# A change to a kernel

A Trainium2 kernel in Tile for eight cores. Each change is traced through the code before it is run; then its result is given, and at the end why.

## The inputs

From the reference program:

~~~python
D_MODEL = 1024
BATCH = 1
SEQ = 1024
DEPTH = 1
FOX_HEADS = 8
FOX_HEAD_DIM = 64
FOX_WIDTH = FOX_HEADS * FOX_HEAD_DIM
Q_BLOCK = 128
GLA_HEADS = 4
GLA_KEY_DIM = 64
GLA_VAL_DIM = 128
GLA_K_WIDTH = GLA_HEADS * GLA_KEY_DIM
GLA_V_WIDTH = GLA_HEADS * GLA_VAL_DIM
GLA_GATE_RANK = 16
GLA_TAU = 16.0
GLA_CHUNK = 64
POOL_WINDOWS = (2, 4, 8, 16)
POOL_GROUPS = len(POOL_WINDOWS)
POOL_GROUP_DIM = 128
POOL_WIDTH = POOL_GROUPS * POOL_GROUP_DIM
N_BRANCHES = 3
RMS_EPS = 1e-6
IN_SPLITS = (FOX_WIDTH, FOX_WIDTH, FOX_WIDTH, FOX_HEADS,
             GLA_K_WIDTH, GLA_K_WIDTH, GLA_V_WIDTH, GLA_GATE_RANK,
             POOL_WIDTH,
             FOX_WIDTH, GLA_V_WIDTH, POOL_WIDTH,
             N_BRANCHES * D_MODEL)
IN_WIDTH = sum(IN_SPLITS)
kernel_name = 'hybrid_fox_gla_pool_gated_block'
_drawn_inputs = setup_float32
def setup_float32(seed: int = 0) -> dict:
    key = jax.random.key(0)
    ks = jax.random.split(key, 18)
    f32 = jnp.float32
    def nrm(k, shape, std):
        return jax.random.normal(k, shape, f32) * std
    return {
        'x': nrm(ks[0], (BATCH, SEQ, D_MODEL), 1.0),
        'c': nrm(ks[1], (BATCH, D_MODEL), 1.0),
        'w_ada': nrm(ks[2], (DEPTH, D_MODEL, 3 * D_MODEL), 0.5 * D_MODEL ** -0.5),
        'b_ada': nrm(ks[3], (DEPTH, 3 * D_MODEL), 0.01),
        'g_pre': 1.0 + nrm(ks[4], (DEPTH, D_MODEL), 0.1),
        'g_post': 1.0 + nrm(ks[5], (DEPTH, D_MODEL), 0.1),
        'w_in': nrm(ks[6], (DEPTH, D_MODEL, IN_WIDTH), D_MODEL ** -0.5),
        'b_forget': 2.0 + nrm(ks[7], (DEPTH, FOX_HEADS), 0.5),
        'w_gla_gate': nrm(ks[8], (DEPTH, GLA_GATE_RANK, GLA_K_WIDTH), GLA_GATE_RANK ** -0.5),
        'b_gla_gate': nrm(ks[9], (DEPTH, GLA_K_WIDTH), 0.1),
        'g_gla_norm': 1.0 + nrm(ks[10], (DEPTH, GLA_V_WIDTH), 0.1),
        'w_pool': nrm(ks[11], (DEPTH, POOL_GROUPS, POOL_GROUP_DIM, POOL_GROUP_DIM), POOL_GROUP_DIM ** -0.5),
        'pool_scale': 1.0 + nrm(ks[12], (DEPTH, POOL_WIDTH), 0.1),
        'w_br_fox': nrm(ks[13], (DEPTH, FOX_WIDTH, D_MODEL), FOX_WIDTH ** -0.5),
        'w_br_gla': nrm(ks[14], (DEPTH, GLA_V_WIDTH, D_MODEL), GLA_V_WIDTH ** -0.5),
        'w_br_pool': nrm(ks[15], (DEPTH, POOL_WIDTH, D_MODEL), POOL_WIDTH ** -0.5),
        'w_out': nrm(ks[16], (DEPTH, D_MODEL, D_MODEL), D_MODEL ** -0.5),
    }
def setup_float32(seed=0):
    import zlib
    import numpy as np
    out = dict(_drawn_inputs(seed))
    spreads = {}
    factors = {'b_ada': 4.411, 'b_gla_gate': 5.77, 'g_gla_norm': 2.82, 'pool_scale': 3.156}
    for name, (base, spread) in spreads.items():
        noise = np.random.default_rng([zlib.crc32(name.encode()), seed]).standard_normal(out[name].shape)
        drawn = base * np.exp(spread * noise) if base else spread * noise
        out[name] = jnp.asarray(drawn.astype(out[name].dtype))
    for name, factor in factors.items():
        out[name] = (out[name] * factor).astype(out[name].dtype)
    return out
def setup_inputs():
    return {k: jnp.asarray(v).astype(jnp.bfloat16) for k, v in setup_float32(0).items()}
~~~

## The kernel

This version passes the check below. Lines that stand in the diff are not repeated here, as marked.

~~~python
import numpy as np
import ml_dtypes
# ... lines 3 to 8 stand in the diff
ALU = mybir.AluOpType
AX = mybir.AxisListType
GROUPS = [list(range(8))]
HEAD = ("core_a", "core_b")
ALLAX = ("core_a", "core_b", "hbm")
O_FQ, O_FK, O_FV, O_FF = 0, 512, 1024, 1536
O_GQ, O_GK, O_GV, O_LR = 1544, 1800, 2056, 2568
O_PU = 2584
O_ZF, O_ZG, O_ZP = 3096, 3608, 4120
O_M = 4632
def input_shard_spec():
    return {
        "w_ada": (None, None, ALLAX),
        "b_ada": (None, ALLAX),
        "b_forget": (None, ALLAX),
        "w_gla_gate": (None, None, HEAD),
        "b_gla_gate": (None, HEAD),
        "g_gla_norm": (None, ALLAX),
        "w_pool": (None, HEAD, None, "hbm"),
        "pool_scale": (None, ALLAX),
    }
def _consts():
    idx = np.arange(128)
    ident = np.eye(128, dtype=np.float32)
    mask_s = np.where(idx[None, :] > idx[:, None], -1e30, 0.0)
    mask_t = mask_s.T
    tri = (idx[:, None] <= idx[None, :]).astype(np.float32)
    ones = np.ones((128, 128), np.float32)
    sel = np.zeros((128, 3, 128), np.float32)
    for k, r in enumerate((5, 6, 7)):
        sel[r, k, :] = 1.0
    cb = np.concatenate([ident, mask_s, mask_t, tri, ones, sel.reshape(128, 384)], axis=1)
    cf = np.concatenate([tri, ones, ident[:, :8]], axis=1)
    bands = np.zeros((4, 128, 2, 144), np.float32)
    for g, w in enumerate((2, 4, 8, 16)):
        tp = idx[:, None]
        t = np.arange(144)[None, :]
        win = ((t - w < tp) & (tp <= t)).astype(np.float32)
        eye = (tp == t).astype(np.float32)
        bands[g, :, 0] = win / np.minimum(t + 1, w) - eye
        bands[g, :, 1] = win / w - eye
    b16 = ml_dtypes.bfloat16
    return cb.astype(b16), cf.astype(np.float32), bands.reshape(4 * 128, 288).astype(b16)
def kernel(tc, ins, outs):
    nc = tc.nc
    out = outs[0]
    x, w_in = ins["x"], ins["w_in"]
    cb_np, cf_np, band_np = _consts()
    cb_d = nc.inline_tensor(cb_np, name="cb_const")
    cf_d = nc.inline_tensor(cf_np, name="cf_const")
    band_d = nc.inline_tensor(band_np, name="band_const")
    pid = nc.partition_id()
    head = pid // 2
# ... lines 62 to 73 stand in the diff
        bada = cp.tile([128, 3], BF, name="bada")
        cb = cp.tile([128, 8 * 128], BF, name="cb")
        ident = cp.tile([128, 128], BF, name="ident")
        cf = cp.tile([128, 264], F32, name="cf")
        band = cp.tile([128, 2, 144], BF, name="band")
        gpre = cp.tile([128, 8], BF, name="gpre")
        bfor = cp.tile([128, 1], BF, name="bfor")
        bgla = cp.tile([128, 1], BF, name="bgla")
        ggla = cp.tile([128, 1], BF, name="ggla")
        pscale = cp.tile([64, 1], BF, name="pscale")
        wgate = cp.tile([128, 128], BF, name="wgate")
        wpool = cp.tile([128, 64], BF, name="wpool")
        ident = ident[:]
        mask_s = cb[:, 128:256]
        mask_t = cb[:, 256:384]
        tri = cb[:, 384:512]
        ones = cb[:, 512:640]
        CT = 464
        CN = 321
        wh = cp.tile([128, 8, CT], BF, name="wh")
        wn = cp.tile([128, 8, CN], BF, name="wn")
        hT = cp.tile([128, 8, 1024], BF, name="hT")
        hT_own = cp.tile([128, 8, 128], BF, name="hT_own")
        nat = cp.tile([128, 8, 384], BF, name="nat")
        wbr = cp.tile([128, 3, 4, 1024], BF, name="wbr")
        oga = [cp.tile([128, 4, 128], BF, name=f"oga{b}") for b in range(3)]
        macc = cp.tile([128, 8, 128], BF, name="macc")
        wmp = st.enter_context(tc.sbuf_pool(name="wmp", bufs=3, reuse_waits="tile"))
        wp = st.enter_context(tc.sbuf_pool(name="work", bufs=1, reuse_waits="tile"))
        def f4(name):
            return wp.tile([128, 1024], F32, name=name, tag="f4", bufs=4)
        def tmp(name):
            return wp.tile([128, 1024], BF, name=name, tag="tmp", bufs=3)
        def big16(name):
            return wmp.tile([128, 8, 1024], BF, name=name, tag="big16")
        xs = big16("xs")
        wada = wp.tile([128, 8, 384], BF, name="wada", tag="ada")
        nc.scalar.preload_act_table_set("natural_log_exp_and_others")
        nc.scalar.dma_start(out=c_col[:], in_=ins["c"][0, :].rearrange("(k p) -> p k", p=128), allow_slow_non_contiguous=True)
        nc.sync.dma_start(out=wada[:], in_=ins["w_ada"][0].rearrange("(k p) c -> p k c", p=128))
        nc.scalar.dma_start(out=ident, in_=cb_d[:, 0:128])
        nc.scalar.dma_start(out=bada[:], in_=ins["b_ada"][0, :].rearrange("(s p) -> p s", p=128), allow_slow_non_contiguous=True)
        def load_x(i):
            nc.sync.dma_start(out=xs[:, i, :], in_=x[0, i * 128:(i + 1) * 128, :])
        def wcols(dst, off, n):
            nc.sync.dma_start(
                out=dst,
                in_=w_in[0, :, bass.ds(off, n)].rearrange("(k p) c -> p k c", p=128),
                allow_slow_non_contiguous=True,
            )
        for i in range(4):
            load_x(i)
        nc.sync.dma_start(out=gpre[:], in_=ins["g_pre"][0, :].rearrange("(k p) -> p k", p=128), allow_slow_non_contiguous=True)
        wcols(wh[:, :, 128:192], O_ZP + pid * 64, 64)
        wcols(wh[:, :, 192:208], O_LR, 16)
        wcols(wn[:, :, 320:321], O_FF + pid, 1)
        wcols(wn[:, :, 256:320], O_FV + pid * 64, 64)
        wcols(wn[:, :, 128:192], O_GV + head * 128 + (64 - half * 64), 64)
        wcols(wn[:, :, 192:256], O_GV + pid * 64, 64)
        wcols(wn[:, :, 0:128], O_PU + head * 128, 128)
        for i in range(4, 8):
            load_x(i)
        nc.sync.dma_start(out=bgla[0:64, :], in_=ins["b_gla_gate"][0, :].unsqueeze(1))
        nc.sync.dma_start(out=bgla[64:128, :], in_=ins["b_gla_gate"][0, :].unsqueeze(1))
        nc.sync.dma_start(out=wgate[64:80, 0:64], in_=ins["w_gla_gate"][0])
        nc.sync.dma_start(out=wgate[64:80, 64:128], in_=ins["w_gla_gate"][0])
        nc.sync.dma_start(out=bfor[:], in_=ins["b_forget"][:, :].to_broadcast([128, 1]))
        wcols(wh[:, :, 208:272], O_FQ + pid * 64, 64)
        wcols(wh[:, :, 272:336], O_FK + pid * 64, 64)
        nc.sync.dma_start(out=cf[:], in_=cf_d[:])
        wcols(wh[:, :, 336:400], O_ZF + pid * 64, 64)
        wcols(wh[:, :, 400:464], O_ZG + pid * 64, 64)
        nc.sync.dma_start(out=cb[:], in_=cb_d[:])
        wcols(wh[:, :, 0:64], O_GQ + head * 64, 64)
        wcols(wh[:, :, 64:128], O_GK + head * 64, 64)
        nc.sync.dma_start(out=band[:], in_=band_d[bass.ds(head * 128, 128), :].rearrange("p (a b) -> p a b", a=2))
        nc.sync.dma_start(out=wpool[:], in_=ins["w_pool"][0, 0])
        nc.sync.dma_start(out=ggla[64:128, :], in_=ins["g_gla_norm"][0, :].unsqueeze(1))
        nc.sync.dma_start(out=pscale[:], in_=ins["pool_scale"][0, :].unsqueeze(1))
        wms = {}
        def load_wm(b):
            wms[b] = big16("wm")
            c0 = O_M + (2, 1, 0)[b] * 1024
            for k in range(0, 8, 4):
                nc.sync.dma_start(out=wms[b][:, k:k + 4, :], in_=w_in[0, k * 128:(k + 4) * 128, c0:c0 + 1024].rearrange("(k p) c -> p k c", p=128))
        def load_wbr(b):
            nc.sync.dma_start(out=wbr[:, b], in_=ins[("w_br_pool", "w_br_gla", "w_br_fox")[b]][0].rearrange("(p j) d -> p j d", j=4))
        for b in range(3):
            load_wm(b)
        for b in range(3):
            load_wbr(b)
        gpost = wp.tile([128, 1024], BF, name="gpost")
        x_own = wp.tile([128, 1024], BF, name="x_own")
        nc.sync.dma_start(out=gpost[:], in_=ins["g_post"][:, :].to_broadcast([128, 1024]))
        nc.sync.dma_start(out=x_own[:], in_=x[0, bass.ds(pid * 128, 128), :])
        e_c = cp.tile([128, 8], F32, name="e_c")
        r_c = cp.tile([128, 8], F32, name="r_c")
        sc = cp.tile([128, 8], BF, name="sc")
        mcol = cp.tile([128, 3], F32, name="mcol")
        modc = cp.tile([128, 8, 3], F32, name="modc")
        acol = cp.tile([128, 8], F32, name="acol")
        ssq = cp.tile([128, 8], F32, name="ssq")
        rstd = cp.tile([128, 8], F32, name="rstd")
        lnt = cp.tile([128, 8], F32, name="lnt")
        eps = cp.tile([128, 1], F32, name="eps")
        nc.gpsimd.memset(eps[:], 1e-6)
        modf = modc[:].rearrange("p r s -> p (r s)")
        ET = mybir.EngineType
        with tc.manual_schedule(engines={ET.Activation, ET.DVE}):
            nc.scalar.activation(e_c[:], c_col[:], ACTF.Exp, scale=-1.0)
            nc.vector.tensor_scalar(e_c[:], e_c[:], 1.0, None, ALU.add)
            nc.vector.reciprocal(r_c[:], e_c[:])
            nc.vector.tensor_tensor(sc[:], r_c[:], c_col[:], ALU.mult)
            pts = {}
            xn = {}
            def sumsq(i, eng):
                junk = f4("junk")
                if eng is nc.scalar:
                    nc.scalar.activation(junk[:], xs[:, i, :], ACTF.Square, accum_out=ssq[:, i:i + 1])
                else:
                    eng.scalar_tensor_tensor(junk[:], xs[:, i, :], 1.0, xs[:, i, :], ALU.mult, ALU.mult, accum_out=ssq[:, i:i + 1])
            def stat(g):
                sl = slice(2 * g, 2 * g + 2)
                nc.scalar.activation(lnt[:, sl], ssq[:, sl], ACTF.Ln, scale=1.0 / 1024, bias=eps[:])
                nc.scalar.activation(rstd[:, sl], lnt[:, sl], ACTF.Exp, scale=-0.5)
            def norm(i, eng):
# ... lines 200 to 214 stand in the diff
                    if k % 4 == 3:
                        nc.scalar.activation(hs, hs, ACTF.Identity, scale=acol[:, k:k + 1], bias=modf[:, k:k + 1])
                    else:
                        nc.vector.tensor_scalar(hs, hs, acol[:, k:k + 1], modf[:, k:k + 1], ALU.mult, ALU.add)
            V, A = nc.vector, nc.scalar
            qa = wp.tile([128, 1024], BF, name="qa")
            ka = wp.tile([128, 1024], BF, name="ka")
            ff = cp.tile([128, 8], F32, name="ff")
            sgn = cp.tile([128, 1], F32, name="sgn")
            zer = cp.tile([128, 8], F32, name="zer")
            lfx = cp.tile([128, 8], F32, name="lfx")
            gsc = cp.tile([128, 1], F32, name="gsc")
            eps4 = cp.tile([128, 1], F32, name="eps4")
            bglaf = cp.tile([128, 1], F32, name="bglaf")
# ... lines 229 to 238 stand in the diff
            with tc.collective(replica_groups=GROUPS, shared_outs=[modc[:]], sems=1) as cc:
                (recv,) = cc.sems
                inc = cc.remote_dma_broadcast_einops(modc[:], mcol[:], remote_sem=recv, repeat="R p f -> S p R f")
                cc.wait_inc(recv, inc, acquire=[modc[:]])
            G = nc.gpsimd
            G.memset(qa[64:96, :], 0.0)
            G.memset(qa[64:66, :], 1.0)
            G.memset(ka[64:96, :], 0.0)
            G.memset(ka[96:97, :], 1.0)
            G.memset(nat[:, :, 320:384], 1.0)
            G.memset(sgn[0:64, :], -1.0 / 16)
# ... lines 250 to 262 stand in the diff
            norm(0, V)
            norm(1, V)
            trans(0)
            trans(1)
            stat(1)
            norm(2, V)
            norm(3, V)
            trans(2)
            trans(3)
            evac(0, V)
            evac(1, A)
            evac(2, V)
# ... lines 275 to 289 stand in the diff
                    col = (q * 4 + e) * 128
# ... lines 291 to 303 stand in the diff
            norm(5, V)
            trans(4)
            trans(5)
            stat(3)
            norm(6, V)
# ... lines 309 to 349 stand in the diff
            nc.tensor.matmul(p_f[:, 0:8], cf[:, 0:128], lf[:], start=True, stop=False)
            nc.tensor.matmul(p_f[:, 0:8], cf[:, 128:256], lfx[:], start=False, stop=True)
# ... lines 352 to 370 stand in the diff
            mid = cum[0:64, :, 63]
            V.tensor_copy(dif[:, 0, 0:1], cum[0:64, 0, 127:128])
            V.tensor_tensor(dif[:, 0, 1:8], cum[0:64, 1:8, 127], cum[0:64, 0:7, 127], ALU.subtract)
# ... lines 374 to 456 stand in the diff
            og_f = wp.tile([64, 1024], BF, name="og_f")
# ... lines 458 to 535 stand in the diff
                        dt = q * 4 + e
# ... lines 537 to 566 stand in the diff
~~~

## The check

Each version is built for the chip and then run in the instruction-level simulator with its race detector on. The run must end, and the outputs must be finite and agree with the reference within bounds. A version can fail by a data race, a semaphore race, a deadlock, NaN or inf, wrong values, a read of memory that it has not written, or a refusal by the build. The simulator fills memory that was never written with NaN and refuses most reads of bytes that still belong to an earlier tile. Tile gives a tile its slot at its first write; tiles of one tag take their slots in the order in which the code first writes them, while other ready work may be reordered; a deadlock over slots is found when the kernel is built.

## Change 1, to the kernel above

~~~diff
--- before.py
+++ after.py
@@ -3,6 +3,8 @@
 from contextlib import ExitStack
 import concourse.bass as bass
 from concourse import mybir
+from concourse.libnrt import get_dma_mask_from_physical
+from concourse.replica_groups import PhysicalAddress, logical_to_physical_core_id
 BF = mybir.dt.bfloat16
 F32 = mybir.dt.float32
 ACTF = mybir.ActivationFunctionType
@@ -62,12 +64,9 @@
     half = pid % 2
     with (
         tc.sbuf_pool(name="const", bufs=1) as cp,
-        tc.psum_pool(name="pbig", bufs=3) as pbig,
-        tc.psum_pool(name="psm", bufs=2) as psm,
+        tc.psum_pool(name="psm", bufs=8) as psm,
         ExitStack() as st,
     ):
-        def big():
-            return pbig.tile([128, 1024], F32, name="big")
         def small():
             return psm.tile([128, 512], F32, name="small")
         c_col = cp.tile([128, 8], BF, name="c_col")
@@ -200,15 +199,15 @@
                 xn[i] = wp.tile([128, 1024], BF, name="xn", tag="xn", bufs=4)
                 eng.tensor_scalar(xn[i][:], xs[:, i, :], rstd[:, i:i + 1], None, ALU.mult)
             def trans(i):
-                pts[i] = psm.tile([128, 8, 128], BF, name="small") if i % 2 and i < 4 else pbig.tile([128, 16, 128], BF, name="big")
+                pts[i] = psm.tile([128, 8, 128], BF, name="small")
                 for k in range(8):
                     nc.tensor.transpose(pts[i][:, k, :], xn[i][:, k * 128:(k + 1) * 128], ident)
             def evac(i, eng):
                 dst = hT[:, :, i * 128:(i + 1) * 128]
                 if eng is nc.scalar:
-                    nc.scalar.copy(dst, pts[i][:, 0:8, :])
+                    nc.scalar.copy(dst, pts[i][:])
                 else:
-                    eng.tensor_copy(dst, pts[i][:, 0:8, :])
+                    eng.tensor_copy(dst, pts[i][:])
             def modulate(h):
                 for k in range(8):
                     hs = hT[:, k, h * 512:(h + 1) * 512]
@@ -229,10 +228,12 @@
             nbgla = cp.tile([128, 1], F32, name="nbgla")
             bforf = cp.tile([128, 1], F32, name="bforf")
             pscf = cp.tile([64, 1], F32, name="pscf")
-            psm_mod = big()
+            psm_mod = small()
             for s in range(3):
                 for k in range(8):
                     nc.tensor.matmul(psm_mod[:, s:s + 1], wada[:, k, s * 128:(s + 1) * 128], sc[:, k:k + 1], start=(k == 0), stop=(k == 7))
+            for k in range(8):
+                nc.tensor.matmul(small()[:, 0:384], wada[:, k, 0:128], wada[:, k, :], start=True, stop=True)
             sumsq(0, A)
             sumsq(1, V)
             nc.vector.tensor_tensor(mcol[:], psm_mod[:, 0:3], bada[:], ALU.add)
@@ -250,13 +251,12 @@
             G.memset(sgn[64:128, :], 1.0 / 16)
             G.memset(zer[:], 0.0)
             G.memset(lfx[:], 0.0)
-            G.memset(gsc[0:64, :], 0.5)
             G.memset(eps4[:], 4e-6)
             G.tensor_copy(bglaf[:], bgla[:])
             G.tensor_scalar(nbgla[:], bgla[:], -1.0, None, ALU.mult)
             G.tensor_copy(bforf[:], bfor[:])
-            G.tensor_scalar(pscf[:], pscale[:], 0.5, None, ALU.mult)
-            G.tensor_scalar(gsc[64:128, :], ggla[64:128, :], 0.5, None, ALU.mult)
+            G.tensor_copy(pscf[:], pscale[:])
+            G.tensor_copy(gsc[64:128, :], ggla[64:128, :])
             stat(0)
             sumsq(2, A)
             sumsq(3, V)
@@ -275,15 +275,20 @@
             evac(3, A)
             nc.vector.scalar_tensor_tensor(acol[:], modf[:, 8:16], 1.0, gpre[:], ALU.add, ALU.mult)
             modulate(0)
-            def proj_h(ps, c0, c1, h):
+            def proj(c0, c1, h):
+                ps = small()
                 for k in range(8):
-                    nc.tensor.matmul(ps[0:c1 - c0, h * 512:(h + 1) * 512], wh[:, k, c0:c1], hT[:, k, h * 512:(h + 1) * 512], start=(k == 0), stop=(k == 7))
+                    nc.tensor.matmul(ps[0:c1 - c0, :], wh[:, k, c0:c1], hT[:, k, h * 512:(h + 1) * 512], start=(k == 0), stop=(k == 7))
+                return ps
             def nat_block(t):
                 ps = small()
                 for k in range(8):
                     nc.tensor.matmul(ps[:, 0:321], hT[:, k, t * 128:(t + 1) * 128], wn[:, k, :], start=(k == 0), stop=(k == 7))
-                V.tensor_copy(ff[:, t:t + 1], ps[:, 320:321])
                 A.copy(nat[:, t, 0:320], ps[:, 0:320])
+                if t < 6:
+                    V.tensor_copy(ff[:, t:t + 1], ps[:, 320:321])
+                else:
+                    A.copy(ff[:, t:t + 1], ps[:, 320:321])
             def filler(b, q):
                 ps = small()
                 for e in range(4):
@@ -291,13 +296,12 @@
                     for k in range(8):
                         nc.tensor.matmul(ps[:, e * 128:(e + 1) * 128], wms[b][:, k, col:col + 128], hT_own[:, k, :], start=(k == 0), stop=(k == 7))
                 V.tensor_copy(tg[:, b, q * 4:(q + 1) * 4, :], ps[:].rearrange("p (a b) -> p a b", a=4))
-            p_zl = big()
             glr = wp.tile([128, 1024], BF, name="glr")
-            proj_h(p_zl, 128, 208, 0)
+            p_zl = proj(128, 208, 0)
             sumsq(4, A)
             sumsq(5, V)
             stat(2)
-            A.copy(glr[0:80, 0:512], p_zl[0:80, 0:512])
+            A.copy(glr[0:80, 0:512], p_zl[0:80, :])
             sumsq(6, A)
             sumsq(7, V)
             norm(4, V)
@@ -309,41 +313,42 @@
             norm(7, V)
             trans(6)
             trans(7)
-            nat_block(0)
             evac(4, V)
             evac(5, A)
-            nat_block(1)
+            nat_block(0)
             evac(6, V)
             evac(7, A)
+            nat_block(1)
             modulate(1)
             nat_block(2)
             nat_block(3)
-            proj_h(p_zl, 128, 208, 1)
-            A.copy(glr[0:80, 512:1024], p_zl[0:80, 512:1024])
-            p_gl = big()
-            for h in range(2):
-                nc.tensor.matmul(p_gl[:, h * 512:(h + 1) * 512], wgate[64:80, :], glr[64:80, h * 512:(h + 1) * 512], start=True, stop=True)
+            p_zl = proj(128, 208, 1)
+            A.copy(glr[0:80, 512:1024], p_zl[0:80, :])
             ga = f4("ga")
             gm = f4("gm")
-            A.activation(ga[:], p_gl[:], ACTF.Abs, bias=bglaf[:])
-            A.activation(gm[:], p_gl[:], ACTF.Relu, scale=-1.0, bias=nbgla[:])
+            for h in range(2):
+                hs = slice(h * 512, (h + 1) * 512)
+                p_gl = small()
+                nc.tensor.matmul(p_gl[:], wgate[64:80, :], glr[64:80, hs], start=True, stop=True)
+                A.activation(ga[:, hs], p_gl[:], ACTF.Abs, bias=bglaf[:])
+                A.activation(gm[:, hs], p_gl[:], ACTF.Relu, scale=-1.0, bias=nbgla[:])
             V.tensor_copy(hT_own[:], hT[:, :, bass.ds(pid * 128, 128)])
             nat_block(4)
             A.activation(ga[:], ga[:], ACTF.Exp, scale=-1.0)
             nat_block(5)
             A.activation(ga[:], ga[:], ACTF.Ln, bias=1.0)
-            nat_block(6)
-            nat_block(7)
             cum = f4("cum")[:].rearrange("p (a b) -> p a b", a=8)
             cumf = cum.rearrange("p a b -> p (a b)")
             V.tensor_tensor_scan(cumf, gm[:], ga[:], 0.0, ALU.add, ALU.add)
+            nat_block(6)
+            nat_block(7)
             fa = cp.tile([128, 8], F32, name="fa")
             fm = cp.tile([128, 8], F32, name="fm")
             lf = cp.tile([128, 8], F32, name="lf")
             A.activation(fa[:], ff[:], ACTF.Abs, bias=bforf[:])
-            V.tensor_scalar(fm[:], ff[:], bforf[:], 0.0, ALU.add, ALU.min)
             A.activation(fa[:], fa[:], ACTF.Exp, scale=-1.0)
             A.activation(fa[:], fa[:], ACTF.Ln, bias=1.0)
+            V.tensor_scalar(fm[:], ff[:], bforf[:], 0.0, ALU.add, ALU.min)
             V.tensor_tensor(lf[:], fm[:], fa[:], ALU.subtract)
             V.tensor_tensor_scan(lfx[:, 1:8], lf[:, 0:7], zer[:, 0:7], 0.0, ALU.add, ALU.add)
             p_f = small()
@@ -352,19 +357,53 @@
             hl = cp.tile([128, 8, 2], BF, name="hl")
             V.tensor_scalar(hl[:, :, 0], p_f[:, 0:8], -1.0, None, ALU.mult)
             V.scalar_tensor_tensor(hl[:, :, 1], p_f[:, 0:8], -1.0, hl[:, :, 0], ALU.mult, ALU.subtract)
-            p_fqk = big()
-            proj_h(p_fqk, 208, 336, 0)
-            proj_h(p_fqk, 208, 336, 1)
-            p_hl = big()
-            for i in range(8):
-                nc.tensor.matmul(p_hl[0:2, i * 128:(i + 1) * 128], hl[:, i, :], ident, start=True, stop=True)
-            A.copy(ka[64:66, :], p_hl[0:2, :])
-            A.mul(qa[0:64, :], p_fqk[0:64, :], 0.125)
-            A.copy(ka[0:64, :], p_fqk[64:128, :])
+            for h in range(2):
+                hs = slice(h * 512, (h + 1) * 512)
+                p_fqk = proj(208, 336, h)
+                A.mul(qa[0:64, hs], p_fqk[0:64, :], 0.125)
+                A.copy(ka[0:64, hs], p_fqk[64:128, :])
+            for h in range(2):
+                p_hl = small()
+                for i in range(4):
+                    nc.tensor.matmul(p_hl[0:2, i * 128:(i + 1) * 128], hl[:, 4 * h + i, :], ident, start=True, stop=True)
+                A.copy(ka[64:66, h * 512:(h + 1) * 512], p_hl[0:2, :])
             rel = f4("rel")[:].rearrange("p (a b) -> p a b", a=8)
             V.tensor_tensor(rel, cum, cum[:, :, 63:64].to_broadcast([128, 8, 128]), ALU.subtract)
             relf = rel.rearrange("p a b -> p (a b)")
+            nm = cp.tile([128, 8], BF, name="nm")
+            nm2 = cp.tile([128, 4, 2], F32, name="nm2")
+            def s_pass(i):
+                w = (i + 1) * 128
+                for hh, h in enumerate(range(0, w, 512)):
+                    ps = small()
+                    e = min(w, h + 512)
+                    diag = e == w
+                    nc.tensor.matmul(ps[:, 0:e - h], qa[0:66, i * 128:(i + 1) * 128], ka[0:66, h:e], start=True, stop=not diag, skip_group_check=True)
+                    if diag:
+                        nc.tensor.matmul(ps[:, w - 128 - h:w - h], ident, mask_s, start=False, stop=True, skip_group_check=True)
+                    dst = nm[:, i:i + 1] if i < 4 else nm2[:, i - 4, hh:hh + 1]
+                    V.tensor_reduce(dst, ps[:, 0:e - h], AX.X, ALU.max, negate=True)
+            def nm_row(h):
+                p_nm = small()
+                for i in range(4):
+                    nc.tensor.matmul(p_nm[0:1, i * 128:(i + 1) * 128], nm[:, 4 * h + i:4 * h + i + 1], ident, start=True, stop=True)
+                A.copy(qa[96:97, h * 512:(h + 1) * 512], p_nm[0:1, :])
+            pT = [wp.tile([128, 1024 - j * 128], BF, name=f"pT{j}") for j in range(8)]
+            def st_pass(j, h):
+                lo = j * 128
+                a, e = max(lo, h * 512), (h + 1) * 512
+                ps = small()
+                diag = a == lo
+                nc.tensor.matmul(ps[:, 0:e - a], ka[0:97, lo:lo + 128], qa[0:97, a:e], start=True, stop=not diag, skip_group_check=True)
+                if diag:
+                    nc.tensor.matmul(ps[:, 0:128], ident, mask_t, start=False, stop=True, skip_group_check=True)
+                A.activation(pT[j][:, a - lo:e - lo], ps[:, 0:e - a], ACTF.Exp)
+            for i in range(4):
+                s_pass(i)
             V.tensor_scalar(relf, relf, -1280.0, 1280.0, ALU.max, ALU.min)
+            A.activation(relf, relf, ACTF.Exp, scale=sgn[:])
+            nm_row(0)
+            p_qk = [proj(0, 128, h) for h in range(2)]
             dif = cp.tile([64, 3, 8], F32, name="dif")
             dec = cp.tile([64, 3, 8], F32, name="dec")
             last = cum[0:64, :, 127]
@@ -374,83 +413,53 @@
             V.tensor_tensor(dif[:, 1, :], last, mid, ALU.subtract)
             V.tensor_copy(dif[:, 2, 0:1], cum[0:64, 0, 63:64])
             V.tensor_tensor(dif[:, 2, 1:8], cum[0:64, 1:8, 63], cum[0:64, 0:7, 127], ALU.subtract)
-            A.activation(relf, relf, ACTF.Exp, scale=sgn[:])
             A.activation(dec[:], dif[:], ACTF.Exp, scale=-1.0 / 16)
-            A.preload_act_table_set("exp_and_others")
-            nm = cp.tile([128, 8], BF, name="nm")
-            def s_pass(i):
-                w = (i + 1) * 128
-                ps = small() if i < 4 else big()
-                for h in range(0, w, 512):
-                    e = min(w, h + 512)
-                    diag = e == w
-                    nc.tensor.matmul(ps[:, h:e], qa[0:66, i * 128:(i + 1) * 128], ka[0:66, h:e], start=True, stop=not diag, skip_group_check=True)
-                    if diag:
-                        nc.tensor.matmul(ps[:, w - 128:w], ident, mask_s, start=False, stop=True, skip_group_check=True)
-                V.tensor_reduce(nm[:, i:i + 1], ps[:, 0:w], AX.X, ALU.max, negate=True)
-            p_z = big()
-            proj_h(p_z, 336, 464, 0)
-            proj_h(p_z, 336, 464, 1)
-            thz = f4("thz")
-            thp = f4("thp")
-            szp = wp.tile([64, 1024], BF, name="szp")
-            sz = wp.tile([128, 1024], BF, name="sz")
-            tg = wp.tile([128, 3, 8, 128], BF, name="tg", tag="ada")
-            for i in range(4):
-                s_pass(i)
-            A.activation(thz[:], p_z[:], ACTF.Tanh, scale=0.5)
-            V.scalar_tensor_tensor(sz[:], thz[:], 1.0, p_z[:], ALU.add, ALU.mult)
-            A.activation(thp[0:64, :], glr[0:64, :], ACTF.Tanh, scale=0.5)
             for i in range(4, 8):
                 s_pass(i)
-            p_qk = big()
-            proj_h(p_qk, 0, 128, 0)
-            proj_h(p_qk, 0, 128, 1)
-            p_nm = big()
-            for i in range(8):
-                nc.tensor.matmul(p_nm[0:1, i * 128:(i + 1) * 128], nm[:, i:i + 1], ident, start=True, stop=True)
-            A.copy(qa[96:97, :], p_nm[0:1, :])
+            V.tensor_tensor(nm[:, 4:8], nm2[:, :, 0], nm2[:, :, 1], ALU.min)
+            for j in range(4):
+                st_pass(j, 0)
+            nm_row(1)
+            tg = wp.tile([128, 3, 8, 128], BF, name="tg", tag="ada")
+            dT = tmp("dT")
+            for h in range(2):
+                p_d = small()
+                for i in range(4 * h, 4 * h + 4):
+                    o = (i % 4) * 128
+                    nc.tensor.matmul(p_d[:, o:o + 128], nat[:, i, 0:128], band[:, min(i, 1), 0:128], start=(o == 0), stop=True, skip_group_check=True)
+                    if i:
+                        nc.tensor.matmul(p_d[:, o:o + 16], nat[:, i - 1, 0:128], band[:, min(i - 1, 1), 128:144], start=False, stop=True, skip_group_check=True)
+                A.copy(dT[:, h * 512:(h + 1) * 512], p_d[:])
             qq = wp.tile([64, 1024], BF, name="qq")
             kk = wp.tile([64, 1024], BF, name="kk")
-            V.scalar_tensor_tensor(qq[:], p_qk[0:64, :], 0.125, relf[0:64, :], ALU.mult, ALU.mult)
-            V.tensor_tensor(kk[:], p_qk[64:128, :], relf[64:128, :], ALU.mult)
-            V.tensor_scalar(sz[:], sz[:], gsc[:], None, ALU.mult)
-            pT = [wp.tile([128, 1024 - j * 128], BF, name=f"pT{j}") for j in range(8)]
-            def st_pass(j):
-                lo = j * 128
-                base = 0 if j < 4 else 512
-                ps = big() if j < 4 else small()
-                first = True
-                for h in range(2):
-                    a, e = max(lo, h * 512), (h + 1) * 512
-                    if a >= e:
-                        continue
-                    nc.tensor.matmul(ps[:, a - base:e - base], ka[0:97, lo:lo + 128], qa[0:97, a:e], start=True, stop=not first, skip_group_check=True)
-                    if first:
-                        nc.tensor.matmul(ps[:, lo - base:lo - base + 128], ident, mask_t, start=False, stop=True, skip_group_check=True)
-                    first = False
-                A.activation(pT[j][:], ps[:, lo - base:1024 - base], ACTF.Exp)
-            filler(0, 0)
+            for h in range(2):
+                hs = slice(h * 512, (h + 1) * 512)
+                V.tensor_tensor(kk[:, hs], p_qk[h][64:128, :], relf[64:128, hs], ALU.mult)
+                V.scalar_tensor_tensor(qq[:, hs], p_qk[h][0:64, :], 0.125, relf[0:64, hs], ALU.mult, ALU.mult)
+            for j in range(8):
+                st_pass(j, 1)
             p_kt = psm.tile([128, 8, 64], BF, name="small")
             for c in range(8):
                 nc.tensor.transpose(p_kt[:, c, :], kk[:, c * 128:(c + 1) * 128], cb[0:64, 0:64])
             kkn = wp.tile([128, 8, 64], BF, name="kkn")
             V.tensor_copy(kkn[:], p_kt[:])
-            for j in range(4):
-                st_pass(j)
-            p_u = big()
-            for c in range(8):
-                nc.tensor.matmul(p_u[0:64, c * 128:(c + 1) * 128], kkn[:, c, :], nat[:, c, 128:256], start=True, stop=True)
             ub = f4("ub")[0:64, :].rearrange("p (a b) -> p a b", a=8)
-            V.tensor_tensor(ub, p_u[0:64, :].rearrange("p (a b) -> p a b", a=8), dec[:, 1, :].unsqueeze(2).to_broadcast([64, 8, 128]), ALU.mult)
-            for j in range(4, 8):
-                st_pass(j)
+            scm = tmp("scm")[:].rearrange("p (a b) -> p a b", a=8)
+            for h in range(2):
+                cs = slice(4 * h, 4 * h + 4)
+                p_u = small()
+                for c in range(4 * h, 4 * h + 4):
+                    nc.tensor.matmul(p_u[0:64, (c % 4) * 128:(c % 4 + 1) * 128], kkn[:, c, :], nat[:, c, 128:256], start=True, stop=True)
+                V.tensor_tensor(ub[:, cs, :], p_u[0:64, :].rearrange("p (a b) -> p a b", a=4), dec[:, 1, cs].unsqueeze(2).to_broadcast([64, 4, 128]), ALU.mult)
+                p_sc = small()
+                for c in range(4 * h, 4 * h + 4):
+                    nc.tensor.matmul(p_sc[:, (c % 4) * 128:(c % 4 + 1) * 128], kk[:, c * 128:(c + 1) * 128], qq[:, c * 128:(c + 1) * 128], start=True, stop=True)
+                V.tensor_tensor(scm[:, cs, :], p_sc[:].rearrange("p (a b) -> p a b", a=4), tri.unsqueeze(1).to_broadcast([128, 4, 128]), ALU.mult)
+            filler(0, 0)
             for c in range(1, 7):
                 V.scalar_tensor_tensor(ub[:, c, :], ub[:, c - 1, :], dec[:, 0, c:c + 1], ub[:, c, :], ALU.mult, ALU.add)
             sb = wp.tile([64, 7, 128], BF, name="sb")
             V.tensor_tensor(sb[:], ub[:, 0:7, :], dec[:, 2, 1:8].unsqueeze(2).to_broadcast([64, 7, 128]), ALU.mult)
-            A.preload_act_table_set("natural_log_exp_and_others")
-            p_pv = big()
             rl = f4("rl")
             rl0 = f4("rl0")[0:64, :]
             ft1 = tmp("ft1")[0:64, :]
@@ -458,78 +467,89 @@
             def pv(h):
                 js = range(4 * h + 4)
                 hs = slice(h * 512, (h + 1) * 512)
+                p_pv = small()
                 for j in js:
                     a, e = max(j * 128, h * 512), (h + 1) * 512
-                    nc.tensor.matmul(p_pv[:, a:e], nat[:, j, 256:384], pT[j][:, a - j * 128:e - j * 128], start=(j == 0), stop=(j == js[-1]), skip_group_check=True)
-                A.activation(rl[64:128, hs], p_pv[64:128, hs], ACTF.Ln)
+                    nc.tensor.matmul(p_pv[:, a - h * 512:], nat[:, j, 256:384], pT[j][:, a - j * 128:e - j * 128], start=(j == 0), stop=(j == js[-1]), skip_group_check=True)
+                A.activation(rl[64:128, hs], p_pv[64:128, :], ACTF.Ln)
                 A.activation(rl0[:, hs], rl[64:128, hs], ACTF.Exp, scale=-1.0)
-                V.tensor_tensor(ft1[:, hs], p_pv[0:64, hs], rl0[:, hs], ALU.mult)
-                V.tensor_tensor(og_f[:, hs], ft1[:, hs], sz[0:64, hs], ALU.mult)
+                V.tensor_tensor(ft1[:, hs], p_pv[0:64, :], rl0[:, hs], ALU.mult)
             def exchange(b, src):
                 with tc.collective(replica_groups=GROUPS, shared_outs=[oga[b][:]], sems=1) as cc:
                     (recv,) = cc.sems
                     inc = cc.remote_dma_broadcast_einops(
                         oga[b][:], src, remote_sem=recv, rearrange="R (p j) (S t) -> S (R p) j t", sizes={"j": 4, "t": 128})
                     cc.wait_inc(recv, inc, acquire=[oga[b][:]])
-            p_sc = big()
-            for c in range(8):
-                nc.tensor.matmul(p_sc[:, c * 128:(c + 1) * 128], kk[:, c * 128:(c + 1) * 128], qq[:, c * 128:(c + 1) * 128], start=True, stop=True)
-            scm = tmp("scm")[:].rearrange("p (a b) -> p a b", a=8)
-            V.tensor_tensor(scm, p_sc[:].rearrange("p (a b) -> p a b", a=8), tri.unsqueeze(1).to_broadcast([128, 8, 128]), ALU.mult)
             pv(0)
+            op_s = tmp("op_s")[0:64, :]
+            for h in range(2):
+                hs = slice(h * 512, (h + 1) * 512)
+                p_o = small()
+                nc.tensor.matmul(p_o[0:64, :], wpool[:], dT[:, hs], start=True, stop=True)
+                A.activation(op_s[:, hs], p_o[0:64, :], ACTF.Identity, scale=pscf[:])
+            osq = tmp("osq")
+            grs = f4("grs")
+            gt1 = tmp("gt1")
+            p_ogs = []
+            for h in range(2):
+                hs = slice(h * 512, (h + 1) * 512)
+                p_og = small()
+                p_ogs.append(p_og)
+                for c in range(4 * h, 4 * h + 4):
+                    o = (c % 4) * 128
+                    nc.tensor.matmul(p_og[:, o:o + 128], nat[:, c, 128:256], scm[:, c, :], start=(o == 0), stop=False, skip_group_check=True)
+                for c in range(max(1, 4 * h), 4 * h + 4):
+                    o = (c % 4) * 128
+                    nc.tensor.matmul(p_og[:, o:o + 128], sb[:, c - 1, :], qq[:, c * 128:(c + 1) * 128], start=False, stop=True, skip_group_check=True)
+                A.activation(osq[:, hs], p_og[:], ACTF.Square)
+            filler(0, 1)
             pv(1)
+            for h in range(2):
+                hs = slice(h * 512, (h + 1) * 512)
+                p_ss = small()
+                nc.tensor.matmul(p_ss[:], ones, osq[:, hs], start=True, stop=True)
+                A.activation(grs[64:128, hs], p_ss[64:128, :], ACTF.Ln, scale=1.0 / 128, bias=eps[64:128, :])
+            A.activation(grs[64:128, :], grs[64:128, :], ACTF.Exp, scale=-0.5)
+            for h in range(2):
+                hs = slice(h * 512, (h + 1) * 512)
+                V.tensor_tensor(gt1[64:128, hs], p_ogs[h][64:128, :], grs[64:128, hs], ALU.mult)
+            szp = wp.tile([64, 1024], BF, name="szp")
+            sz = wp.tile([128, 1024], BF, name="sz")
+            for h in range(2):
+                hs = slice(h * 512, (h + 1) * 512)
+                p_z = proj(336, 464, h)
+                A.activation(sz[:, hs], p_z[:], ACTF.Silu)
+            A.activation(szp[:], glr[0:64, :], ACTF.Silu)
+            og_g = wp.tile([128, 1024], BF, name="og_g")
+            og_p = wp.tile([64, 1024], BF, name="og_p")
+            V.tensor_tensor(og_f[:], ft1, sz[0:64, :], ALU.mult)
             exchange(2, og_f[:])
-            p_og = big()
-            for c in range(8):
-                nc.tensor.matmul(p_og[:, c * 128:(c + 1) * 128], nat[:, c, 128:256], scm[:, c, :], start=(c % 4 == 0), stop=False, skip_group_check=True)
-            for c in range(1, 8):
-                nc.tensor.matmul(p_og[:, c * 128:(c + 1) * 128], sb[:, c - 1, :], qq[:, c * 128:(c + 1) * 128], start=False, stop=True, skip_group_check=True)
-            osq = tmp("osq")
-            A.activation(osq[:], p_og[:], ACTF.Square)
-            p_ss = big()
-            for h in range(2):
-                nc.tensor.matmul(p_ss[:, h * 512:(h + 1) * 512], ones, osq[:, h * 512:(h + 1) * 512], start=True, stop=True)
-            grs = f4("grs")
-            A.activation(grs[64:128, :], p_ss[64:128, :], ACTF.Ln, scale=1.0 / 128, bias=eps[64:128, :])
-            A.activation(grs[64:128, :], grs[64:128, :], ACTF.Exp, scale=-0.5)
-            filler(0, 1)
-            p_d = big()
-            for i in range(8):
-                nc.tensor.matmul(p_d[:, i * 128:(i + 1) * 128], nat[:, i, 0:128], band[:, min(i, 1), 0:128], start=(i % 4 == 0), stop=True, skip_group_check=True)
-                if i:
-                    nc.tensor.matmul(p_d[:, i * 128:i * 128 + 16], nat[:, i - 1, 0:128], band[:, min(i - 1, 1), 128:144], start=False, stop=True, skip_group_check=True)
-            dT = tmp("dT")
-            A.copy(dT[:], p_d[:])
-            gt1 = tmp("gt1")
-            og_g = wp.tile([128, 1024], BF, name="og_g")
-            V.tensor_tensor(gt1[64:128, :], p_og[64:128, :], grs[64:128, :], ALU.mult)
+            V.tensor_scalar(sz[64:128, :], sz[64:128, :], gsc[64:128, :], None, ALU.mult)
             V.tensor_tensor(og_g[64:128, :], gt1[64:128, :], sz[64:128, :], ALU.mult)
             exchange(1, og_g[64:128, :])
-            p_o = big()
-            for h in range(2):
-                nc.tensor.matmul(p_o[0:64, h * 512:(h + 1) * 512], wpool[:], dT[:, h * 512:(h + 1) * 512], start=True, stop=True)
-            og_p = wp.tile([64, 1024], BF, name="og_p")
-            V.scalar_tensor_tensor(szp[:], thp[0:64, :], 1.0, glr[0:64, :], ALU.add, ALU.mult)
-            V.scalar_tensor_tensor(og_p[:], p_o[0:64, :], pscf[:], szp[:], ALU.mult, ALU.mult)
+            V.tensor_tensor(og_p[:], op_s, szp[:], ALU.mult)
             exchange(0, og_p[:])
+            A.activation(tg[:, 0], tg[:, 0], ACTF.Tanh, scale=0.5)
             filler(1, 0)
             filler(1, 1)
+            A.activation(tg[:, 1], tg[:, 1], ACTF.Tanh, scale=0.5)
             filler(2, 0)
             filler(2, 1)
+            A.activation(tg[:, 2], tg[:, 2], ACTF.Tanh, scale=0.5)
             wout = big16("wout")
             nc.sync.dma_start(out=wout[:], in_=ins["w_out"][0].rearrange("(k p) d -> p k d", p=128))
-            for b in (2, 1, 0):
-                A.activation(tg[:, b], tg[:, b], ACTF.Tanh, scale=0.5)
             A.preload_act_table_set("natural_log_exp_and_others")
             gcol = cp.tile([128, 8], BF, name="gcol")
-            V.tensor_copy(gcol[:], modf[:, 16:24])
-            pg = big()
-            for k in range(8):
-                nc.tensor.matmul(pg[:, k * 128:(k + 1) * 128], gcol[:, k:k + 1].to_broadcast([128, 128]), ident, start=True, stop=True)
+            nc.gpsimd.tensor_copy(gcol[:], modf[:, 16:24])
             gg = f4("gg")
-            V.tensor_tensor(gg[:], pg[:], gpost[:], ALU.mult)
+            for h in range(2):
+                hs = slice(h * 512, (h + 1) * 512)
+                pg = small()
+                for k in range(4):
+                    nc.tensor.matmul(pg[:, k * 128:(k + 1) * 128], gcol[:, 4 * h + k:4 * h + k + 1].to_broadcast([128, 128]), ident, start=True, stop=True)
+                V.tensor_tensor(gg[:, hs], pg[:], gpost[:, hs], ALU.mult)
             ytmp = tmp("ytmp")[:].rearrange("p (a b) -> p a b", a=8)
-            for b in (2, 1, 0):
+            for b in range(3):
                 for q in range(2):
                     ps = small()
                     for e in range(4):
@@ -537,30 +557,47 @@
                         for j in range(4):
                             nc.tensor.matmul(ps[:, e * 128:(e + 1) * 128], wbr[:, b, j, dt * 128:(dt + 1) * 128], oga[b][:, j, :], start=(j == 0), stop=(j == 3))
                     sl = slice(q * 4, q * 4 + 4)
-                    dst = macc if b == 2 else ytmp
+                    dst = macc if b == 0 else ytmp
                     V.scalar_tensor_tensor(dst[:, sl, :], tg[:, b, sl, :], 1.0, ps[:].rearrange("p (a b) -> p a b", a=4), ALU.add, ALU.mult)
-                    if b != 2:
+                    if b:
                         V.tensor_tensor(macc[:, sl, :], ytmp[:, sl, :], macc[:, sl, :], ALU.add)
             mT = macc
-            p_out = big()
             oss = cp.tile([128, 2], F32, name="oss")
             os1 = cp.tile([128, 1], F32, name="os1")
             ors = cp.tile([128, 1], F32, name="ors")
             junk2 = wp.tile([128, 512], BF, name="junk2")
-            fin = wp.tile([128, 1024], BF, name="fin")
             ft = f4("ft")
-            for h in range(2):
-                for k in range(8):
-                    nc.tensor.matmul(p_out[:, h * 512:(h + 1) * 512], mT[:, k, :], wout[:, k, h * 512:(h + 1) * 512], start=(k == 0), stop=(k == 7))
-                A.activation(junk2[:], p_out[:, h * 512:(h + 1) * 512], ACTF.Square, accum_out=oss[:, h:h + 1])
-                V.tensor_tensor(ft[:, h * 512:(h + 1) * 512], p_out[:, h * 512:(h + 1) * 512], gg[:, h * 512:(h + 1) * 512], ALU.mult)
+            p_out = [small(), small()]
+            for kq in range(2):
+                for h in range(2):
+                    for k in range(4 * kq, 4 * kq + 4):
+                        nc.tensor.matmul(p_out[h][:], mT[:, k, :], wout[:, k, h * 512:(h + 1) * 512], start=(k == 0), stop=(k == 7))
+            for h in range(2):
+                A.activation(junk2[:], p_out[h][:], ACTF.Square, accum_out=oss[:, h:h + 1])
+                V.tensor_tensor(ft[:, h * 512:(h + 1) * 512], p_out[h][:], gg[:, h * 512:(h + 1) * 512], ALU.mult)
             V.tensor_tensor(os1[:], oss[:, 0:1], oss[:, 1:2], ALU.add)
             A.activation(ors[:], os1[:], ACTF.Ln, scale=1.0 / 1024, bias=eps4[:])
             A.activation(ors[:], ors[:], ACTF.Exp, scale=-0.5)
-            V.scalar_tensor_tensor(fin[:], ft[:], ors[:], x_own[:], ALU.mult, ALU.add)
+            fins = [wp.tile([128, 512], BF, name=f"fin{h}") for h in range(2)]
+            for h in range(2):
+                hs = slice(h * 512, (h + 1) * 512)
+                V.scalar_tensor_tensor(fins[h][:], ft[:, hs], ors[:], x_own[:, hs], ALU.mult, ALU.add)
             every = big16("every")
-            with tc.collective(replica_groups=GROUPS, shared_outs=[every[:]], sems=1) as cc:
-                (recv,) = cc.sems
-                inc = cc.remote_dma_broadcast_einops(every[:], fin[:], remote_sem=recv, repeat="R p f -> S p R f")
-                cc.wait_inc(recv, inc, acquire=[every[:]])
-            nc.sync.dma_start(out=out[0].rearrange("(r p) d -> p r d", p=128), in_=every[:])
+            with tc.collective(replica_groups=GROUPS, shared_outs=[every[:]], sems=2) as cc:
+                recv = cc.sems
+                for arm in tc.SwitchCoreId([ET.Pool, ET.SP], n=128):
+                    rank = arm.logical % 8
+                    base = arm.logical - rank
+                    to = PhysicalAddress.from_phys(logical_to_physical_core_id(base, arm.node_id_4), node_id=arm.node_id_4)
+                    mask = get_dma_mask_from_physical(arm.pa.phys, to.phys)
+                    for h in range(2):
+                        cc.remote_dma(every[:, rank, h * 512:(h + 1) * 512], fins[h][:], remote_sem=recv[h], pid=to.pnc, routing_id=to.rid, dma_engine_mask=mask)
+                    if rank == 0:
+                        total = 0
+                        for r in range(8):
+                            src = logical_to_physical_core_id(base + r, arm.node_id_4)
+                            total += bin(get_dma_mask_from_physical(src, to.phys)).count("1")
+                        for h in range(2):
+                            hs = slice(h * 512, (h + 1) * 512)
+                            cc.wait_inc(recv[h], total, acquire=[every[:, :, hs]])
+                            nc.sync.dma_start(out=out[0, :, hs].rearrange("(r p) d -> p r d", p=128), in_=every[:, :, hs])
~~~

### Trace

1. Hunks in order.
 - Imports: routing helpers.
 - Pools: `pbig` goes; `psm` has `bufs=8`, one tag "small", 2 KiB tiles.
 - `trans`/`evac`: all through [128,8,128] BF.
 - `psm_mod` becomes `small()`; eight extra matmuls on `wada`.
 - Gate constants: the 0.5 factors go, and `gsc[0:64]` is no longer written.
 - Projections, nat blocks, glr, ga/gm, p_fqk, p_hl: per half, one bank each.
 - s_pass, nm_row, st_pass, dT, p_u, p_sc: moved and split; new `nm2`.
 - pv, op_s, p_ogs, p_ss, Silu gates, exchanges: new order; tags "tmp" and "f4".
 - Branch sum runs over b = 0, 1, 2; gcol on GpSimd.
 - Tail: `p_out` as two tiles, `fins` as two tiles, a two-semaphore gather to rank 0, and `out` written there.

2. PSUM size. [128,512] F32 is 2048 bytes per partition, [128,8,128] BF is 2048 and `p_kt` is 1024. Eight slots of one bank make 16 KiB, all of PSUM. The extra matmuls write 384 fp32 columns, 1536 bytes, and nobody reads them. Their operands are loaded `wada`. Closed.

3. "small" liveness. ACT and DVE keep code order. Can a held tile block the tag? Take the worst stretch: `p_qk` holds two tiles until the kk/qq lines. Between them come s_pass(4..7), 8 tiles; st_pass(0..3, 0), 4; nm_row(1), 1; p_d, 2. If slots strictly rotated, the ninth tile would want p_qk[0]'s slot while DVE's kk sits behind that tile's reduction, which would be a cycle. Slots, however, are taken from a free pool, so six remain and each s_pass tile frees after its `V.tensor_reduce`. That reduction needs no later DVE or ACT instruction. ACT frees the st_pass, nm_row and dT tiles in order. No cycle.

4. Other held tiles. trans(0..3) holds four until evac 0..3; trans(4..7) holds four. `p_ogs` holds two over filler(0,1), pv(1) and two p_ss tiles: six slots for four tiles. `p_out` holds two. Closed.

5. "tmp", three slots. First writes: dT (ACT), scm (DVE), ft1 (DVE in pv(0)), op_s (ACT), osq (ACT), gt1 (DVE), ytmp (DVE).
 - op_s is fourth; ft1 lives until og_f and scm until p_og, so it needs dT. dT ends at the p_o matmul for h=1. That matmul writes its own `small()` and needs nothing from op_s, so PE can run it while the h=0 activation waits.
 - osq is fifth, with ft1 and op_s held; it needs scm, whose last reader is `p_ogs[1]`'s first loop. That loop needs no osq, and a bank is free.
 - gt1 is sixth; osq ends with the second p_ss matmul, which precedes grs and hence gt1.
 - ytmp comes after og_f, og_g and og_p. Closed.

6. "f4", four slots. After the junks: ga, gm, cum, rel fill four. The scan frees ga and gm; ub takes one, rl another. dif and rel finish cum before rl0 is wanted; kk/qq free rel before grs. gg and ft find rl, rl0, ub free. Closed.

7. "ada" and "big16". tg first writes after all `wada` readers, the extra matmuls included; those read no tg. wout needs wm0 after filler(0,·), and `every` needs a further freed slot after the branch-1 fillers. Closed.

8. Softmax row maxima. i=0: w=128, e=128, diag, mask at column 0. i=3: w=512, mask at 384. i=4: h=0 has e=512, not diag, stop=True; h=512 has e=640, mask at w-128-h=0. i=7: the second half spans 512 columns, mask at 384. Both columns of `nm2[:, i-4, :]` are written. With `negate=True` each is minus a maximum, and `ALU.min` of them is minus the larger. Right.

9. st_pass. (0,0): a=0, e=512, diag. (3,0): 128 columns into pT[3][:, 0:128]. (0,1): a=512, no mask, pT[0][:, 512:1024]. (3,1): pT[3][:, 128:640]. (7,1): 128 columns with mask. Half 0 needs qa row 96 for 0:512, from nm_row(0); half 1 needs nm_row(1), which is placed before. Rows 66:96 are memset, and ka[64:66] is written before s_pass. pv(0) reads pT[j] up to 512-128j, all written. Closed.

10. Accumulation bits. In p_d and p_og `start=(o == 0)` is the first matmul of each bank; the Trainium skill says a start clears the whole bank's bits over the written quadrants, so later columns overwrite once and then add. p_og h=0 skips c=0 in the state pass (no earlier state); h=1 takes c=4..7 with sb[3..6]. p_u, p_sc, p_hl, p_nm and pg start each closed column group separately, and cleared bits leave data intact. `p_out` interleaves two groups, but in two banks. Closed.

11. Gates. Old: (tanh(z/2)+1)·z·0.5 = silu(z). New: Silu directly, with gsc = ggla and pscf = pool_scale without 0.5. gsc[0:64] has no reader now, since the scaling reads only `gsc[64:128, :]`. Does a missing table matter? The skill puts a load before every activation needing one. op_s rounds p_o·scale to bf16 once more, a small error. The final `ft` uses eps4 = 4e-6 with unchanged tg+1, as before.

12. Operand rules. The og_g inputs both start at 64; og_f and og_p inputs at 0; the kk line has one PSUM and one SBUF input. gcol on GpSimd reads SBUF `modf`, not PSUM. The Pool copy needs no gg, so gg waiting on it closes no loop.

13. Branch order. b=0 writes macc halves; b=1, 2 write ytmp and add. oga[0] arrives last and DVE waits on it first; exchange(0) depends on og_p, earlier on DVE. Closed.

14. Final gather. Each core sends `fins[h]` to `every[:, rank, half]` on rank 0 of its group of eight: disjoint bytes for ranks 0..7. recv[0] and recv[1] each take one stream, and rank 0 waits for `total`, the sum of the eight mask popcounts including its own. The skill warns about two transfers sharing a semaphore where a partial count passes; here the wait is for the full sum, so no subset meets it. Each `out` write follows the wait that acquires its half. Early arrival at a busy slot on rank 0 is the concern of the collective's `shared_outs`, as with the other exchanges. How many increments one masked remote DMA posts is not shown by the printed lines.

15. Does any core miss its output? Only `rank == 0` writes `out`; ranks 1..7 leave theirs unwritten. The printed check does not say whether each core's copy is compared. This is the one open point, with the mask count behind it.

16. Weighing: slots, banks, values and operands close. The riskiest new access is the rank-0 store of `every`, closed by `cc.wait_inc(recv[h], total, acquire=[every[:, :, hs]])`. The forecast is a pass, with doubt left for the gather's output on other ranks.

Verdict before the run: it passes the check (chance of passing: 73 in 100).

### Result

The version passed the check.

## Why change 1 passed

A near version read memory that it had not written, or went out of bounds:

~~~text
concourse.bass_interp.WorkerFailure: Worker process crashed during simulation: 3 (exit code 1), 4 (exit code 1), 5 (exit code 1), 8 (exit code 1)
Worker 3 raised RuntimeError: Attempt to read data for sbuf tensor every_1281 (id: 126) accessed memory that's potentially conflicting with
- wm_179 (line 107, id: 32)
(The other workers' errors are in this exception's `raised`, and on stderr.)
~~~

From that version to this one:

~~~diff
--- before.py
+++ after.py
@@ -586,5 +586,5 @@
             with tc.collective(replica_groups=GROUPS, shared_outs=[every[:]], sems=2) as cc:
                 recv = cc.sems
-                for arm in tc.SwitchCoreId([ET.Pool], n=128):
+                for arm in tc.SwitchCoreId([ET.Pool, ET.SP], n=128):
                     rank = arm.logical % 8
                     base = arm.logical - rank
@@ -599,6 +599,5 @@
                             total += bin(get_dma_mask_from_physical(src, to.phys)).count("1")
                         for h in range(2):
-                            cc.wait_inc(recv[h], total, acquire=[every[:, :, h * 512:(h + 1) * 512]])
-            for h in range(2):
-                hs = slice(h * 512, (h + 1) * 512)
-                nc.sync.dma_start(out=out[0, :, hs].rearrange("(r p) d -> p r d", p=128), in_=every[:, :, hs])
+                            hs = slice(h * 512, (h + 1) * 512)
+                            cc.wait_inc(recv[h], total, acquire=[every[:, :, hs]])
+                            nc.sync.dma_start(out=out[0, :, hs].rearrange("(r p) d -> p r d", p=128), in_=every[:, :, hs])
~~~

The weakest place is the read of `every`. Under `rank = arm.logical % 8`, all eight cores send their halves to rank 0 only, so on the other seven ranks nothing writes `every`. Its tag "big16" has `bufs=3`, so those bytes still belong to an earlier tile.

The near version had the arms on Pool only and put `nc.sync.dma_start(out=out[0, :, hs]...` after the join, where every rank runs it. Its message names a read of `every_1281` conflicting with `wm_179`, raised by worker 3, with workers 3, 4, 5 and 8 crashing. Those are likely non-zero ranks; the message gives no rank. Waiting is no cure, since the join only pads the count and moves no data.

Here the store stands under `if rank == 0:`, and `ET.SP` joins the switch, so the SP store belongs to the arm. Rank 0's read is ordered too: `cc.wait_inc` executes nothing itself, but its `acquire=[every[:, :, hs]]` makes the arm's later store wait for `total` on `recv[h]`. Ranks 0 to 7 fill all eight `every[:, rank, ...]` rows of that half first.

The rule comes from the message and the check's text: most reads of bytes that still belong to an earlier tile are refused.

On a chip. No chip run of this version is shown, and a pass in the simulator leaves that open.

The trace in hindsight. The forecast was right. One step slips on a side point: step 11 says that the final `ft` uses eps4, but `eps4` is the bias of the `Ln` that makes `ors`, which scales `ft` into `fins`. Steps 14 and 15 decide it, but only in part: step 15 says "Only `rank == 0` writes `out`" without adding that this keeps the other seven ranks from reading an unfilled `every`, and no step weighs `ET.SP` in the switch. Step 16 credits the wait alone.

The pass settles the doubt of step 15, since this check accepts `out` from rank 0 only, and that of step 14, since `total` is reached and met. Step 14 rested on the other exchanges for early arrivals, whose protection is not printed.

To carry over. When a broadcast gather is replaced by sends to one rank and nothing else writes the destination buffer on the others, check that every read of it runs only on that rank and behind the acquire that covers it, as here in that rank's arm, with the reading engine listed in the switch.
